# A change to a kernel

A Trainium2 kernel in raw Bass. Each change is traced through the code before it is run; then its result is given, and at the end why.

## The inputs

From the reference program:

~~~python
D_MODEL = 1024
BATCH = 1
SEQ = 512
DEPTH = 1
HEAD_DIM = 64
A_HEADS = 6
A_BRANCHES = ((128, 1), (512, 4), (2048, 16))
B_HEADS = 4
B_KEY_DIM = 32
B_VAL_DIM = 64
B_GATE_RANK = 16
B_GATE_TAU = 16.0
B_CHUNK = 16
C_HEADS = 6
C_BLOCK = 256
C_TOPK = 3
C_QCHUNK = 16
REL_BUCKETS = 32
REL_MAX_DIST = 2048
D_FF = 4 * D_MODEL
EPS = 1e-6
NEG_INF = -1e30
A_WIDTH = A_HEADS * HEAD_DIM
B_QK = B_HEADS * B_KEY_DIM
B_WIDTH = B_HEADS * B_VAL_DIM
C_WIDTH = C_HEADS * HEAD_DIM
MIX_WIDTH = A_WIDTH + B_WIDTH + C_WIDTH
IN_SIZES = (A_WIDTH, A_WIDTH, A_WIDTH, B_QK, B_QK, B_WIDTH, B_WIDTH, B_GATE_RANK, C_WIDTH, C_WIDTH, C_WIDTH)
IN_WIDTH = sum(IN_SIZES)
D_RNN = 1280
RNN_BLOCK = 64
N_RNN_BLOCKS = D_RNN // RNN_BLOCK
CONV_WIDTH = 4
LRU_C = 8.0
N_HEADS_MLA = 16
QK_NOPE = 64
QK_ROPE = 32
V_HEAD = 64
Q_LORA = 384
KV_LORA = 256
ROPE_THETA = 10000.0
Q_BLOCK = 128
D_FF_2 = 2816
FFN_CONV = 3
D_IN = D_RNN + Q_LORA + KV_LORA + QK_ROPE + 2 * D_MODEL
def setup_inputs(seed=0):
    out = dict(first_inputs(seed))
    for name, value in second_inputs(seed + 1).items():
        if name != "x":
            out[name + "_2"] = value
    return out
def setup_inputs(seed=0):
    import zlib
    import numpy as np
    out = dict(_drawn_inputs(seed))
    spreads = {}
    factors = {'norm1_w': 3.622,
     'gla_b_a': 4.137,
     'gla_norm_w': 8.0,
     'norm2_w': 3.366,
     'final_norm_w': 2.829,
     'b_ada_2': 3.409,
     'norm1_g_2': 8.0,
     'conv_b_2': 7.486,
     'b_gate_a_2': 64.0,
     'b_gate_x_2': 64.0,
     'q_norm_g_2': 8.0,
     'w_uq_2': 3.319,
     'kv_norm_g_2': 8.0,
     'norm2_g_2': 8.0,
     'ffn_conv_b_2': 33.593,
     'final_g_2': 7.708}
    for name, (base, spread) in spreads.items():
        noise = np.random.default_rng([zlib.crc32(name.encode()), seed]).standard_normal(out[name].shape)
        drawn = base * np.exp(spread * noise) if base else spread * noise
        out[name] = __import__('jax').numpy.asarray(drawn.astype(out[name].dtype))
    for name, factor in factors.items():
        out[name] = (out[name] * factor).astype(out[name].dtype)
    return out
~~~

## The kernel

This version passes the check below. Parts that the changes do not touch are left out, as marked.

~~~python
import math
from contextlib import ExitStack
import numpy as np
import concourse.bass as bass
from concourse import mybir
F32 = mybir.dt.float32
F32R = mybir.dt.float32r
I32 = mybir.dt.int32
ACT = mybir.ActivationFunctionType
ALU = mybir.AluOpType
AX_X = mybir.AxisListType.X
ds = bass.ds
P = 128
SEQ = 512
D_MODEL = 1024
KT = D_MODEL // P
TB = SEQ // P
EPS = 1e-6
NEG = -1e30
BIG = 3e38
HEAD_DIM = 64
A_HEADS = C_HEADS = 6
A_BRANCHES = ((128, 1), (512, 4), (2048, 16))
B_HEADS, B_KEY, B_VAL, B_RANK, B_TAU = 4, 32, 64, 16, 16.0
# ... lines 25 to 31 left out
PAIRS = (A_HEADS + C_HEADS) // 2
TAB = SEQ + P
GLA_GROUP = 4
GLA_GROUPS = B_VAL // GLA_GROUP
# ... lines 36 to 41 stand in the diff
N_MLA, NOPE, ROPE, VH, Q_LORA, KV_LORA = 16, 64, 32, 64, 384, 256
QKD = NOPE + ROPE
QT, KVT = Q_LORA // P, KV_LORA // P
# ... lines 45 to 59 left out
VEC = {}
# ... lines 61 to 65 left out
        VEC[_name] = _at
# ... lines 67 to 69 left out
SUM_ROWS = P // GLA_GROUP
SUM_GROUPS = SUM_ROWS // B_HEADS
C_HEADSUM = C_STRIP + SEQ
# ... lines 73 to 111 left out
def peeled(eng, n, body):
    body(0)
    repeat(eng, n - 1, lambda i: body(i + 1))
class Steps:
    def __init__(self, eng, sem):
        self.eng, self.sem, self.before, self.k, self.at, self.inside = eng, sem, 0, 0, 0, False
# ... lines 118 to 120 left out
        self.k, self.at, self.per, self.inside = 0, per * i, per, True
    def leave(self, rounds):
        assert self.k == self.per, (self.k, self.per)
        self.before, self.k, self.at, self.inside = self.before + self.per * rounds, 0, 0, False
    def done(self, ins):
        self.k += 1
        ins.then_inc(self.sem, 1)
        self.eng.wait_ge(self.sem, self.at + (self.before + self.k))
class Phase:
    slots = 0
    blocks = 0
    def __init__(self, nb, ks=(KT,), counted=True):
        assert counted or nb % 2 == 0
        self.n0, self.b0, self.nb, self.ks = Phase.slots, Phase.blocks, nb, ks
# ... lines 135 to 138 left out
    def bank(self, b):
        return (self.b0 + b) % 2
def hybrid_stack(nc, io, out):
    Phase.slots = Phase.blocks = 0
    ctx = ExitStack()
    with ctx:
        sems = {}
        def S(name):
            if name not in sems:
                sems[name] = ctx.enter_context(nc.semaphore(name))
            return sems[name]
# ... lines 150 to 154 left out
        def keep(name, shape, dt=F32):
            t = place(name, shape, top[0], dt)
            top[0] += -(-size(shape) // 64) * 64
            return t
        xT = keep("xT", [P, KT, SEQ])
        actH = keep("actH", [P, KT, SEQ], F32R)
        actL = keep("actL", [P, KT, SEQ], F32R)
        Wraw = [keep(f"Wraw{i}", [P, KT, P]) for i in range(2)]
        WH = [keep(f"WH{i}", [P, KT, P], F32R) for i in range(2)]
        WL = [keep(f"WL{i}", [P, KT, P], F32R) for i in range(2)]
# ... lines 165 to 171 stand in the diff
        gainA = keep("gainA", [P, 2, KT])
        nsp = keep("nsp", [P, 3, RT])
        stat = keep("stat", [P, 4, 2, TB])
        astat = keep("astat", [P, 3, 2, TB, 2])
        rstd = keep("rstd", [P, SEQ])
        T = [keep(f"T{i}", [P, SEQ]) for i in range(6)]
# ... lines 178 to 181 left out
        def headsum(u):
            at = C_HEADSUM + SUM_ROWS - B_HEADS * (u + 1)
            return const[:, at:at + SUM_ROWS]
        epsc = const[:, C_EPS:C_EPS + 1]
        def region(specs, start=R):
            made, at = [], start
# ... lines 188 to 205 left out
        UH, UL, adaacc = region([
# ... lines 207 to 220 left out
        ps = ctx.enter_context(nc.psum_tensor("ps", [P, 8, SEQ], F32))
# ... lines 222 to 228 left out
        gOut = Phase(KT)
        gFF = [(Phase(KT, counted=False), Phase(KT, counted=False)) for _ in range(FF_GROUPS)]
        gX = Phase(RT)
# ... lines 232 to 237 left out
        gOut2 = Phase(KT)
# ... lines 239 to 260 left out
        def landed(ph, j, i=0, per=2):
            slot = ph.slot(j)
            k = len([x for x in range(j + 1) if ph.slot(x) == slot])
            return s_raw[slot], i * (16 * loads[ph] * (per // 2)) + (slot_base[ph][slot] + 16 * loads[ph] * k)
# ... lines 265 to 270 stand in the diff
            for other, tiles, split, running in norms:
# ... lines 272 to 279 stand in the diff
        def _(sp):
            def load(n, slot, pieces):
                if not isinstance(n, int) or n >= 2:
# ... lines 283 to 470 left out
        def _(pool):
# ... lines 472 to 480 left out
            def power(name, at=0):
                pool.wait_ge(*N(name, "mean", 1))
                nc.gpsimd.tensor_tensor(rtok[:, at + 1, :], rtok[:, at, :], half[:], ALU.pow).then_inc(S("norm_power"), 1)
            nc.gpsimd.memset(half[:], -0.5).then_inc(S("half_set"), 1)
            nc.gpsimd.memset(ones[:], 1.0).then_inc(S("ones_set"), 1)
# ... lines 486 to 512 left out
            nc.gpsimd.memset(adaacc[:], 0.0).then_inc(S("ada_used"), 1)
            lows(gOut, 2, KT // 2 - 1, first=2)
            def ff_group(o):
                for gi in range(2):
                    for half in range(2):
# ... lines 518 to 523 left out
                        else:
                            low(ph.n0, ph.slot(0))
                            power("n2")
                            low(ph.n0 + 1, ph.slot(1))
                            repeat(pool, KT // 2 - 1, lambda p: body(p + 1))
# ... lines 529 to 536 stand in the diff
            lows(gX, 2, RT // 2 - 1, first=2)
            lows(gGate, 2, KT)
            lows(gLat, 2, (QT + KVT) // 2)
# ... lines 540 to 555 left out
        def _(act):
            own = Steps(act, S("scalar_steps"))
            A = nc.scalar.activation
            def high(ph, j, n, loaded, kts=KT):
                act.wait_ge(*loaded)
                if not isinstance(n, int) or n >= 2:
                    act.wait_ge(s_mm, n - 1)
                slot = ph.slot(j)
                A(WH[slot][:, 0:kts, :], Wraw[slot][:, 0:kts, :], ACT.Copy).then_inc(s_hi, 1)
# ... lines 565 to 570 left out
            def ff_high(ph, j, o, p, at=0):
                per = FF_SLOTS
                sem, v = landed(ph, j)
                high(ph, j, 2 * FF_SLOTS * o + 2 * p + (ph.n0 + j), (sem, 16 * per * o + 16 * p + v))
            def squares(name, tiles, src):
                for k in range(tiles):
                    if k >= 2:
                        act.wait_ge(*N(name, "summed", k - 1))
                    A(T[k % 2][:], src(k), ACT.Square).then_inc(S("norm_squared"), 1)
            def square(name, k, j, there, at=0, acc=5, weight=None):
                act.wait_ge(*there)
                if not isinstance(k, int) or k >= 3:
                    act.wait_ge(*N(name, "added", k - 2))
                A(T[acc if isinstance(k, int) and k == 0 else at + j][:], xT[:, ds(k, 1), :].rearrange("p a t -> p (a t)"),
                  ACT.Square, **({} if weight is None else {"scale": vec[:, ds(k + VEC[weight], 1)]})
                  ).then_inc(N(name, "squared", 0)[0], 1)
            def root(name, sums, dim, dst=None, bank=2):
                act.wait_ge(*N(name, "summed", sums))
                A((rstd if dst is None else dst)[:], ps[:, bank, :], ACT.Sqrt, bias=epsc, scale=1.0 / dim
                  ).then_inc(S("norm_root"), 1)
            def norm_highs(name, tiles, dsts, shift=None):
                for k in range(tiles):
                    act.wait_ge(*N(name, "scaled", k + 1))
# ... lines 594 to 614 left out
            A(T[1][:], T[1][:], ACT.Ln, bias=ones[:, 0:1]).then_inc(S("gla_log"), 1)
# ... lines 616 to 619 left out
            def qk_evac(i, j):
                act.wait_ge(s_mm, 4 * i + (gQK.n0 + j + 1))
                A((qT, kT)[j % 2][:, ds(i + (PAIRS // 2) * (j // 2), 1), :].rearrange("p a t -> p (a t)"),
                  ps[:, gQK.bank(j), :], ACT.Copy).then_inc(s_ev, 1)
# ... lines 624 to 628 left out
            last = PAIRS // 2 - 1
# ... lines 630 to 643 left out
            for v in range(PAIRS):
# ... lines 645 to 649 left out
                A(T[2 + v % 2][:], ps[:, gV.bank(v), :], ACT.Copy).then_inc(s_ev, 1)
# ... lines 651 to 696 left out
            for p in range(PAIRS + 1):
                a_step(p)
            pair_high("a", PAIRS - 1, actH)
# ... lines 700 to 710 stand in the diff
            norm_highs("n2", KT, lambda k: actH[:, k, :])
            A(cact[:], vec[:, VEC["c_2"]:VEC["c_2"] + KT], ACT.Silu).then_inc(S("c_ready"), 1)
            own.done(A(nsp[:, 1, :], vec[:, VEC["lru_param_2"]:VEC["lru_param_2"] + RT], ACT.Abs))
            A(nsp[:, 1, :], nsp[:, 1, :], ACT.Exp, scale=-1.0).then_inc(S("lru_exp"), 1)
            def relu(ph, o, gi, p, j):
# ... lines 716 to 720 left out
                A(T[j][:], ps[:, ph.bank(j), :], ACT.Relu).then_inc(s_ev_act, 1)
# ... lines 722 to 727 left out
            def ff_group(o):
                for gi in range(2):
# ... lines 730 to 743 left out
                    last = o == FF_GROUPS // 2 - 1 and gi == 1
# ... lines 745 to 753 left out
            def final_squares(p, j):
                there = (S("x_added"), 2 * p + (KT * (FF_GROUPS - 1) + j + 1))
                square("n3", 2 * p + j, j, there)
                square("n4", 2 * p + j, j, there, 2, 4, "final_norm_w")
            ff_group(0)
# ... lines 759 to 767 stand in the diff
                return vec[:, ds(t + (VEC[name] + j), 1)]
            def rnn_sigmoids(t, j):
                act.wait_ge(S("rnn_gated"), t + (j + 1))
                if not isinstance(t, int) or t > 0:
# ... lines 772 to 843 left out
            def head_high(s, par):
                sem, v = landed(gHead, par)
                p = (s - par) // 2 if isinstance(s, int) else None
                high(gHead, par, s + gHead.n0, (sem, 64 * p + v) if p is not None else (sem, (s - par) * 32 + v),
# ... lines 848 to 890 left out
            def pm_round(p):
                for j in range(2):
                    sem, v = landed(gPM, 2 + j)
                    high(gPM, j, 2 * p + (gPM.n0 + 2 + j), (sem, 16 * p + v))
# ... lines 895 to 911 left out
            def up_round(p):
                for j in range(2):
                    for h in range(2):
                        sem, v = landed(gUp, 2 * j + 2 + h)
                        high(gUp, h, 4 * p + (gUp.n0 + 2 * j + 2 + h), (sem, 32 * p + v))
# ... lines 917 to 932 left out
            def down_round(i, last=False):
                for j in range(2 * n):
                    if not (last and j >= 2 * n - 2):
                        high(gDown, 2 + j, 2 * n * i + (gDown.n0 + 2 + j), landed(gDown, 2 + j, i, 2 * n), DOWN_KS[(2 + j) % n])
                    if j % n == n - 1:
                        if j // n or not isinstance(i, int) or i > 0:
                            row_tile(2 * i + j // n - 1, 1 - j // n)
                        square("n6", 2 * i + j // n, j // n, (s_ev, 2 * i + (gDown.b0 + j // n + 1)))
# ... lines 941 to 944 left out
            act.wait_ge(*N("n6", "power", 1))
            for t in range(1, TB, 2):
                A(yrow[:, t, :], yrow[:, t, :], ACT.Copy, scale=rtok[:, 1, t:t + 1]).then_inc(S("rows_scaled1"), 1)
        @block.vector
        def _(dve):
            own = Steps(dve, S("vector_steps"))
            V = nc.vector
            def vcol(name, k=0):
                return vec[:, VEC[name] + k:VEC[name] + k + 1]
            def copies(ph, per, rounds, dst, first=0, after=0):
                def body(i):
                    for j in range(per):
                        n = per * i + (ph.n0 + first + j)
                        dve.wait_ge(s_mm, n + 1)
# ... lines 959 to 965 stand in the diff
                    dve.wait_ge(*N(name, "added", k - 1))
                V.tensor_tensor(T[acc][:], T[acc][:], T[at + j][:], ALU.add).then_inc(N(name, "added", 0)[0], 1)
            def adds(ph, name, gate=None, per=1):
                def body(i):
                    for j in range(2):
                        dve.wait_ge(s_mm, 2 * per * i + (ph.n0 + per * (j + 1)))
                        x = xT[:, ds(2 * i + j, 1), :].rearrange("p a t -> p (a t)")
                        if gate is None:
                            V.tensor_tensor(x, ps[:, ph.bank(j), :], x, ALU.add).then_inc(s_ev, 1)
                        else:
                            V.scalar_tensor_tensor(x, ps[:, ph.bank(j), :], mod[:, ds(2 * i + (gate + j), 1)], x,
# ... lines 977 to 986 stand in the diff
            def norm_split(name, tiles, src, gain, dstL, dstH, shift=None, bank=2):
                for k in range(tiles):
                    if k >= 2:
                        low(name, k - 2, dstL, dstH, shift)
                    if k >= 4:
                        dve.wait_ge(*N(name, "low", k - 3))
                    norm_scaled(name, k, src, gain, ps[:, bank, :])
                for k in range(tiles - 2, tiles):
# ... lines 995 to 998 left out
            def norm_parts(name, *args, **kw):
                dve.wait_ge(*N(name, "spread", 1))
                norm_split(name, *args, **kw)
            def low(name, k, dstL, dstH, shift):
                dve.wait_ge(*N(name, "high", k + 1))
# ... lines 1004 to 1009 left out
            for k in range(KT):
# ... lines 1011 to 1013 left out
                if k >= 2:
                    add_square("n1", k - 2, k % 2)
            add_square("n1", KT - 2, 0)
            add_square("n1", KT - 1, 1)
            for g, (at, n) in enumerate(VEC_ROWS):
                dve.wait_ge(S("vec_transposed"), g + 1)
                V.tensor_copy(vec[:, at:at + n], ps[:, 2 + g, 0:n]).then_inc(S("vecs_turned"), 1)
            dve.wait_ge(S("vecs_turned"), len(VEC_GROUPS))
            for par in range(2):
                dve.wait_ge(S(f"x_turned{par}"), KT // 2)
            mean("n1", 1)
            dve.wait_ge(S("tabs_made"), 1)
            dve.wait_ge(S("tables_loaded"), 64)
            for h in range(2):
                q = slice(h * TAB // 2, (h + 1) * TAB // 2)
                V.scalar_tensor_tensor(tabs[:, q], ps[0:2 * PAIRS, 3 + h, 0:TAB // 2], math.sqrt(HEAD_DIM), maskt[:, q],
                                       ALU.mult, ALU.add).then_inc(S("tabs_ready"), 1)
            norm_parts("n1", KT, lambda k: xT[:, k, :], lambda k: vcol("norm1_w", k), lambda k: actL[:, k, :],
# ... lines 1032 to 1037 left out
            V.tensor_scalar(T[0][:], ps[:, 2, :], vcol("gla_b_a"), 0.0, ALU.add, ALU.min).then_inc(S("gla_zmin"), 1)
# ... lines 1039 to 1101 left out
            def logits(pre, lp, s, par, i, z, scale):
# ... lines 1103 to 1105 left out
                V.tensor_tensor_reduce(lp[:, par, off:off + n], ps[:, S_BANK[i], 0:n], z((TB - 1 - i) * P), -scale, BIG,
                                       ALU.add, ALU.min, stat[:, 0, par, i:i + 1]).then_inc(S(pre + "_logits"), 1)
# ... lines 1108 to 1161 left out
                    a_recips(p, TB - 1)
                if p >= 1:
                    a_turned(p - 1, TB - 1)
# ... lines 1165 to 1171 stand in the diff
                       lambda k: actH[:, k, :])
            dve.wait_ge(S("c_ready"), 1)
            sp0, sp1, sp2 = nsp[:, 0, :], nsp[:, 1, :], nsp[:, 2, :]
            dve.wait_ge(S("lru_exp"), 1)
            own.done(V.tensor_scalar(sp0, sp1, 2.0, None, ALU.add))
# ... lines 1177 to 1188 left out
            def ada_chunk(o, gi, half, p, j, h):
                c = 4 * KT * o + 2 * p + (2 * KT * gi + KT * half + j)
                e = 2 * h + j
                nth = KT * o + (KT // 2 * gi + KT // 4 * half)
                q = (p - h) // 2 if isinstance(p, int) else None
                v = 16 * nth + (16 * q if q is not None else (p - h) * 8) + 16
                dve.wait_ge(S(f"ada_loaded{e}"), v)
                dve.wait_ge(S("ada_used"), c + 1)
                q = adaacc[:, ds(ADA_COLS * (4 * o + 2 * gi + half), ADA_COLS)]
                V.scalar_tensor_tensor(q, wada[:, e, :], cact[:, ds(2 * p + j, 1)], q, ALU.mult, ALU.add
                                       ).then_inc(S("ada_used"), 1)
            def by_two(body):
                return lambda q: (body(2 * q, 0), body(2 * q + 1, 1))
            def ff_group(o):
                for gi in range(2):
                    one, two = gFF[gi]
                    def first(p, h, one=one, gi=gi):
# ... lines 1206 to 1215 left out
                            V.tensor_tensor(u(UL), T[2 + j][:], u(UH).bitcast(F32), ALU.subtract).then_inc(S("hid_low"), 1)
                        for j in range(2):
                            ada_chunk(o, gi, 0, p, j, h)
# ... lines 1219 to 1230 stand in the diff
                    (peeled if last else repeat)(dve, KT // 4, by_two(second))
# ... lines 1232 to 1257 stand in the diff
            dve.wait_ge(S("mod_ready"), 2)
            def conv(t, j):
                dve.wait_ge(s_mm, t + (gX.n0 + j + 1))
                y = lambda a: xc[:, ds(t + j, 1), a:SEQ].rearrange("p a t -> p (a t)")
                w = lambda k: vec[:, ds(t + (VEC["conv_w_2"] + RT * k + j), 1)]
                own.done(V.tensor_scalar(y(0), ps[:, gX.bank(j), :], w(CONV_W - 1),
                                         vec[:, ds(t + (VEC["conv_b_2"] + j), 1)], ALU.mult, ALU.add))
# ... lines 1265 to 1312 left out
            def pr_round(i):
                for j in range(2):
                    dve.wait_ge(s_mm, 4 * i + (gPR.n0 + 2 * j + 2))
                    g = gR[:, ds(2 * i + j, 1), :].rearrange("p a t -> p (a t)")
                    V.tensor_tensor(g, ps[:, gPR.bank(j), :], g, ALU.mult).then_inc(s_ev, 1)
# ... lines 1318 to 1335 left out
            dve.wait_ge(*N("nq", "root", 1))
# ... lines 1337 to 1339 left out
            dve.wait_ge(*N("nkv", "root", 1))
# ... lines 1341 to 1343 left out
            dve.wait_ge(*N("nq", "low", QT))
# ... lines 1345 to 1347 left out
            V.tensor_tensor(T[4][NOPE:P, :], ps[NOPE:P, gRope.bank(0), :], CS[NOPE:P, :], ALU.mult).then_inc(s_ev, 1)
# ... lines 1349 to 1386 left out
            def pm_round(i):
                for j in range(2):
                    dve.wait_ge(s_mm, 2 * i + (gPM.n0 + j + 1))
                    m = lambda t: t[:, ds(2 * i + j, 1), :].rearrange("p a t -> p (a t)")
                    if not isinstance(i, int) or i > 0:
                        dve.wait_ge(S("merged_low"), 2 * i + (j - 1))
                    V.tensor_tensor(T[j][:], ps[:, gPM.bank(j), :], m(gM), ALU.mult).then_inc(s_ev, 1)
                    dve.wait_ge(s_ev, 2 * i + (gPM.b0 + j + 1))
                    V.tensor_tensor(T[j][:], T[j][:], m(gR), ALU.add).then_inc(S("merged"), 1)
                for j in range(2):
                    m = lambda t: t[:, ds(2 * i + j, 1), :].rearrange("p a t -> p (a t)")
# ... lines 1398 to 1404 stand in the diff
                       lambda k: actH[:, k, :], shift=lambda k: mod[:, 3 * KT + k:3 * KT + k + 1])
            def ffn_conv(t, j, h, dst, sem):
                dve.wait_ge(s_mm, 2 * t + (gUp.n0 + h + 1))
                w = lambda k: vec[:, ds(t + (VEC[f"ffn_conv_w{k}"] + FT * h), 1)]
                own.done(V.tensor_scalar(dst[:, j, :], ps[:, gUp.bank(h), :], w(FFN_CONV - 1),
                                         vec[:, ds(t + (VEC["ffn_conv_b_2"] + FT * h), 1)], ALU.mult, ALU.add))
                own.done(V.scalar_tensor_tensor(dst[:, j, 1:SEQ], ps[:, gUp.bank(h), 0:SEQ - 1], w(FFN_CONV - 2),
                                                dst[:, j, 1:SEQ], ALU.mult, ALU.add))
                V.scalar_tensor_tensor(dst[:, j, 2:SEQ], ps[:, gUp.bank(h), 0:SEQ - 2], w(FFN_CONV - 3),
                                       dst[:, j, 2:SEQ], ALU.mult, ALU.add).then_inc(S(sem), 1)
# ... lines 1415 to 1429 left out
            def down_round(i):
                for j in range(2):
                    k = 2 * i + j
                    dve.wait_ge(s_mm, 2 * len(DOWN_KS) * i + (gDown.n0 + len(DOWN_KS) * (j + 1)))
                    x = xT[:, ds(k, 1), :].rearrange("p a t -> p (a t)")
                    V.scalar_tensor_tensor(x, ps[:, gDown.bank(j), :], mod[:, ds(2 * i + (5 * KT + j), 1)], x,
                                           ALU.mult, ALU.add).then_inc(s_ev, 1)
                    dve.wait_ge(s_ev, 2 * i + (gDown.b0 + j + 1))
                    if not isinstance(i, int) or i > 0:
                        dve.wait_ge(S("y_turned"), k - 1)
# ... lines 1440 to 1446 stand in the diff
            for t in range(0, TB, 2):
                V.tensor_scalar(yrow[:, t, :], yrow[:, t, :], rtok[:, 1, t:t + 1], None, ALU.mult
                                ).then_inc(S("rows_scaled0"), 1)
        @block.tensor
        def _(pe):
            MM = nc.tensor.matmul
            def three(o, wh, wl, ah, al, first, last):
                MM(o, wh, ah, start=first, stop=False)
                MM(o, wh, al, start=False, stop=False)
                return MM(o, wl, ah, start=False, stop=last)
            def block_product(ph, n, j, q, actin, k0, ready, evac, after=None):
                kts, last = ph.ks[q], q == len(ph.ks) - 1
                slot, bank = ph.slot(len(ph.ks) * j + q), ph.bank(j)
# ... lines 1460 to 1463 left out
                for k in range(kts):
                    if ready is not None:
                        pe.wait_ge(*ready(k0 + k))
                    mm = three(ps[:, bank, :], WH[slot][:, k, :], WL[slot][:, k, :], actin(0, k0 + k), actin(1, k0 + k),
                               q == 0 and k == 0, last and k == kts - 1)
                    if k == kts - 1:
                        mm.then_inc(s_mm, 1)
# ... lines 1471 to 1485 left out
            def mean_square(name, tiles, bank=2):
                for k in range(tiles):
# ... lines 1488 to 1498 stand in the diff
                    mm = MM(ps[:, bank, t * P:(t + 1) * P], rtok[:, at, t:t + 1].to_broadcast([P, P]), ident,
                            start=True, stop=True)
                mm.then_inc(S("norm_spread"), 1)
            def keep_clock(n, bank=7):
# ... lines 1503 to 1510 stand in the diff
            def pair_product(ph, n, actin, ready, evac, order=range(KT), lag=KT):
                for step in range(KT + lag):
                    for j, at in ((0, step), (1, step - lag)):
                        if not 0 <= at < KT:
                            continue
                        if at == 0:
# ... lines 1517 to 1522 left out
                        mm = three(ps[:, ph.bank(j), :], WH[ph.slot(j)][:, k, :], WL[ph.slot(j)][:, k, :], actin(0, k),
                                   actin(1, k), at == 0, at == KT - 1)
                        if at == KT - 1:
                            mm.then_inc(s_mm, 1)
            pe.wait_ge(S("const_loaded"), 16)
            for k in range(KT):
# ... lines 1529 to 1531 left out
                for t in range(TB):
                    mm = nc.tensor.transpose(ps[:, 6 + k % 2, t * P:(t + 1) * P], xn[:, t, k * P:(k + 1) * P], ident)
                mm.then_inc(S("x_transposed"), 1)
            pe.wait_ge(S("vec_loaded"), 16 * sum(len(g) for g in VEC_GROUPS))
# ... lines 1536 to 1542 stand in the diff
                mm = MM(ps[0:2 * PAIRS, 3 + h, 0:TAB // 2], relb[:], onehot[:, h * TAB // 2:(h + 1) * TAB // 2],
                        start=True, stop=True)
            mm.then_inc(S("tabs_made"), 1)
            spread("n1", N("n1", "power", 1))
            n1 = lambda k: N("n1", "low", k + 1)
            pair_product(gB, gB.n0, x_in, n1, lambda j: [], lag=LAG)
# ... lines 1549 to 1551 left out
            MM(ps[:, 2, :], wa2[:], bT[0:B_RANK, NB_B - 1, :], start=True, stop=True).then_inc(S("gla_z"), 1)
            def gla_sums(g, par):
                bank, u = 2 + g // SUM_GROUPS, g % SUM_GROUPS
                def after(k):
# ... lines 1556 to 1558 left out
                    for j in range(GLA_GROUP):
                        mm = MM(ps[SUM_ROWS * j:SUM_ROWS * (j + 1), bank, :], headsum(u), qs[:, par, j, :],
                                start=(u == 0), stop=(u == SUM_GROUPS - 1))
                    mm.then_inc(S("gla_summed"), GLA_GROUP)
                return after
            def turn_sums(b):
                pe.wait_ge(S("gla_out_of_psum"), b + 1)
                for t in range(TB):
                    mm = nc.tensor.transpose(ps[:, 2 + b, t * P:(t + 1) * P], T[b][:, t * P:(t + 1) * P], ident)
                mm.then_inc(S("gla_tokens"), 1)
# ... lines 1569 to 1575 left out
            def turn_values(v):
# ... lines 1577 to 1579 left out
                for t in range(TB):
                    q = slice(t * P, (t + 1) * P)
                    mm = nc.tensor.transpose(ps[:, 5 + v % 2, q], T[2 + v % 2][:, q], ident)
                mm.then_inc(S("v_turned"), 1)
# ... lines 1584 to 1592 left out
            for e in range(2):
                for t in range(TB):
                    mm = nc.tensor.transpose(ps[:, 5 + e, t * P:(t + 1) * P], oTok[:, t, e * P:(e + 1) * P], ident)
                mm.then_inc(S("gla_turned"), 1)
            S_BANK = (3, 4, 2, 3)
            def scores(pre, s, i, q, k):
# ... lines 1599 to 1603 left out
                MM(ps[:, S_BANK[i], 0:n], q(i), k(n), start=True, stop=True).then_inc(S(pre + "_scored"), 1)
            def turn(pre, lp, s, par, i, weighed):
# ... lines 1606 to 1609 left out
                for k in range(i + 1):
                    mm = nc.tensor.transpose(ps[:, 5 + i % 2, k * P:(k + 1) * P],
                                             lp[:, par, off + k * P:off + (k + 1) * P], ident)
                mm.then_inc(S(pre + "_turned"), 1)
            def weigh(pre, pt, s, par, p, v):
# ... lines 1615 to 1617 left out
                for k in range(TB):
                    mm = MM(ps[HEAD_DIM * par:HEAD_DIM * (par + 1), 7, k * P:SEQ], v(k), pt[:, k, k * P:SEQ],
                            start=(k == 0), stop=(k == TB - 1))
                mm.then_inc(S(pre + "_weighted"), 1)
# ... lines 1622 to 1629 left out
            def a_turn(p, i):
                off = i * (i + 1) // 2 * P
                for e in range(2):
# ... lines 1633 to 1637 left out
                    for k in range(i + 1):
                        mm = nc.tensor.transpose(ps[:, a_bank(p, i, e), k * P:(k + 1) * P],
                                                 LP[:, p % 2, e, off + k * P:off + (k + 1) * P], ident)
                    mm.then_inc(S("a_turned"), 1)
            def a_weigh(p):
# ... lines 1643 to 1646 left out
                for k in range(TB):
                    for e in range(2):
                        q = slice(HEAD_DIM * e, HEAD_DIM * (e + 1))
                        mm = MM(ps[q, 7, k * P:SEQ], Vt[:, p, k, q], PT[:, e, k, k * P:SEQ], start=(k == 0), stop=(k == TB - 1))
                mm.then_inc(S("a_weighted"), 1)
# ... lines 1652 to 1665 left out
            pair_product(gOut, gOut.n0, x_in, lambda k: (S("a_low"), k + 1) if k < PAIRS else (S("gla_low"), k + 1 - PAIRS),
                         lambda j: free(gOut.b0 + j), [*range(PAIRS, KT), *range(PAIRS)])
            products(gOut, 2, KT // 2 - 1, x_in, first=2)
            norm_factors("n2")
            n2 = lambda k: N("n2", "low", k + 1)
            def ada_sums(f):
                pe.wait_ge(S("ada_used"), 1 + KT * (f + 1))
                for m in range(f * ADA_COLS // P, (f + 1) * ADA_COLS // P):
                    mm = MM(ps[:, 3, m:m + 1], adaacc[:, m * P:(m + 1) * P], ones[:, 0:1], start=True, stop=True)
                mm.then_inc(S("ada_summed"), 1)
            def ff_group(o):
                for gi in range(2):
                    one, two = gFF[gi]
                    hid = lambda part, k, gi=gi: (UH, UL)[part][:, KT * gi + k, :]
                    blocks = KT * (2 * o + gi)
                    n = 2 * FF_SLOTS * o
                    def first(p, one=one, blocks=blocks, n=n):
                        for j in range(2):
                            block_product(one, 2 * p + (n + one.n0 + j), j, 0, x_in, 0, None,
                                          [(S("hid_relu"), 2 * p + (blocks + j - 1))])
# ... lines 1686 to 1692 stand in the diff
                        for j in range(2):
                            block_product(two, 2 * p + (n + two.n0 + j), j, 0, hid, 0, None,
# ... lines 1695 to 1711 stand in the diff
            def rnn_gate(t, j):
                pe.wait_ge(S(f"rnn_weights{j}"), t * 32 + 64)
                pe.wait_ge(s_ev, t + (gX.b0 + j + 1))
                if not isinstance(t, int) or t > 0:
                    pe.wait_ge(S("rnn_sig"), 2 * t + (2 * j - 2))
                x = xc[:, ds(t + j, 1), :].rearrange("p a t -> p (a t)")
                MM(ps[:, 2 + 2 * j, :], BDa[:, j, :], x, start=True, stop=True)
                MM(ps[:, 3 + 2 * j, :], BDx[:, j, :], x, start=True, stop=True).then_inc(S("rnn_gated"), 1)
# ... lines 1720 to 1741 left out
            pe.wait_ge(*N("nkv", "low", KVT))
            pe.wait_ge(s_ev, gPR.b0 + KT)
            def head_products(s, par):
# ... lines 1745 to 1748 left out
                for k in range(KVT):
                    mm = three(ps[:, 1, :], WH[slot][:, QT + k, :], WL[slot][:, QT + k, :], actH[:, QT + k, :], actL[:, QT + k, :],
                               k == 0, k == KVT - 1)
                mm.then_inc(S("m_kv_made"), 1)
                if not isinstance(s, int) or s > 0:
                    pe.wait_ge(S("m_q_ready"), s)
                for k in range(QT):
                    mm = three(ps[:, 0, :], WH[slot][:, k, :], WL[slot][:, k, :], actH[:, k, :], actL[:, k, :],
                               k == 0, k == QT - 1)
                mm.then_inc(s_mm, 1)
            def head_values(s):
                pe.wait_ge(S("m_k_ready"), s + 1)
                pe.wait_ge(S("m_v_rows"), s + 1)
                for t in range(TB):
                    mm = MM(ps[:, 1, t * VH:(t + 1) * VH], Vf[NOPE:P, t * P:(t + 1) * P], ident[NOPE:P, NOPE:P],
                            start=True, stop=True)
                mm.then_inc(S("m_v_turned"), 1)
# ... lines 1766 to 1806 left out
            def turn_rows(k, par):
# ... lines 1808 to 1810 left out
                for t in range(TB):
                    mm = nc.tensor.transpose(ps[:, 4 + par, t * P:(t + 1) * P], yout[:, par, t * P:(t + 1) * P], ident)
                mm.then_inc(S("y_turned"), 1)
            def down_round(i):
                n = len(DOWN_KS)
                for j in range(2):
                    b = 2 * i + (gDown.b0 + j)
                    for q in range(n):
                        block_product(gDown, 2 * n * i + (gDown.n0 + n * j + q), j, q, y_in, sum(DOWN_KS[:q]),
                                      (lambda k: (S("up_low"), k + 1)) if j == 0 and isinstance(i, int) else None,
                                      [(s_ev, b - 1), (S(("up_gate", "up_value")[j]), FT)])
                        if q == 0 and (j or not isinstance(i, int)):
# ... lines 1823 to 1829 stand in the diff
          "w_ukv_2", "w_proj_rnn_2", "w_proj_mla_2", "w_out_2", "norm2_g_2", "w_up_2", "ffn_conv_w_2", "ffn_conv_b_2",
          "w_down_2", "final_g_2"]
WITHOUT_LAYERS = {"x", "rel_bias", "final_norm_w", "positions_2", "final_g_2"}
# ... lines 1833 to 1850 left out
~~~

## The check

Each version is built for the chip and then run in the instruction-level simulator with its race detector on. The run must end, and the outputs must be finite and agree with the reference within bounds. A version can fail by a data race, a semaphore race, a deadlock, NaN or inf, wrong values, a read of memory that it has not written, or a refusal by the build. The simulator fills memory that was never written with NaN and refuses most reads of bytes that still belong to an earlier tile.

## Change 1, to the kernel above

~~~diff
--- before.py
+++ after.py
@@ -36,6 +36,7 @@
 FF_GROUPS = 4 * D_MODEL // D_MODEL
 ADA_COLS = 6 * D_MODEL // KT
 ADA_DEEP = 4
+ADA_LATE = 5
 D_RNN, RNN_BLOCK, CONV_W, LRU_C = 1280, 64, 4, 8.0
 RT = D_RNN // P
 LOG_TERMS = tuple(range(17, 0, -2))
@@ -165,7 +166,7 @@
         const = keep("const", [P, N_CONST])
         ones = keep("ones", [P, P])
         half = keep("half", [P, TB])
-        rtok = keep("rtok", [P, 4, TB])
+        rtok = keep("rtok", [P, 6, TB])
         vec = keep("vec", [P, N_VEC])
         cact = keep("cact", [P, KT])
         mod = keep("mod", [P, 6 * KT])
@@ -265,6 +266,8 @@
         norms = [("n1", KT, 1, 1), ("n2", KT, 1, 1), ("n3", KT, 0, 1), ("n4", KT, 1, 1), ("nq", QT, 1, 0),
                  ("nkv", KVT, 1, 0), ("n5", KT, 1, 1), ("n6", KT, 0, 1)]
         def N(name, kind, v):
+            if kind in ("mean", "power", "spread"):
+                name = {"n3": "n4", "n4": "n3"}.get(name, name)
             apart = kind in ("squared", "added")
             if name == "n4" and apart:
                 return S("n4_" + kind), v
@@ -272,8 +275,8 @@
                 if other == name:
                     return S("norm_" + kind), v
                 if other != "n4" or not apart:
-                    v += {"root": 1 - running, "mean": running, "power": running, "spread": running, "squared": tiles, "added": (tiles - 1) * running, "summed": 1 if running else tiles,
-                          "done": tiles * (1 - split)}.get(kind, tiles * split)
+                    v += {"root": 1 - running, "mean": running, "power": running, "spread": running, "squared": tiles, "added": (tiles - 2) * running,
+                          "started": running, "summed": 1 if running else tiles, "done": tiles * (1 - split)}.get(kind, tiles * split)
         FF_SLOTS = 2 * KT
         block = ctx.enter_context(nc.Block())
         @block.sync
@@ -529,8 +532,8 @@
             for o in range(FF_GROUPS // 2):
                 ff_group(o)
             lows(gX, 2, 1)
+            power("n4", 2)
             power("n3")
-            power("n4", 2)
             pool.wait_ge(S("ada_used"), 1 + 2 * KT * FF_GROUPS)
             nc.gpsimd.memset(BDa[:], 0.0).then_inc(S("bd_cleared"), 1)
             nc.gpsimd.memset(BDx[:], 0.0).then_inc(S("bd_cleared"), 1)
@@ -700,11 +703,13 @@
             def out_squares(name, ph, next_high):
                 def body(i, last=False):
                     for j in range(2):
-                        if last:
-                            next_high(j)
-                        else:
+                        if last and j == 0:
+                            next_high(0)
+                        elif not last:
                             high(ph, 2 + j, 2 * i + (ph.n0 + 2 + j), landed(ph, 2 + j, i))
                         square(name, 2 * i + j, j, (s_ev, 2 * i + (ph.b0 + j + 1)))
+                    if last:
+                        next_high(1)
                 peeled(act, KT // 2 - 1, body)
                 body(KT // 2 - 1, True)
             out_squares("n2", gOut, lambda j: ff_high(gFF[0][0], j, 0, 0))
@@ -759,9 +764,10 @@
             for j in range(2):
                 ff_high(gFF[0][0], j, 1, 0)
             ff_group(1)
-            for j in range(2):
-                high(gX, j, gX.n0 + j, landed(gX, j))
-                final_squares(KT // 2 - 1, j)
+            high(gX, 0, gX.n0, landed(gX, 0))
+            final_squares(KT // 2 - 1, 0)
+            final_squares(KT // 2 - 1, 1)
+            high(gX, 1, gX.n0 + 1, landed(gX, 1))
             act.wait_ge(S("mod_ready"), 1)
             norm_highs("n4", KT, lambda k: actH[:, k, :], lambda k: mod[:, k:k + 1])
             def bias_at(name, t, j):
@@ -959,7 +965,7 @@
                         V.tensor_copy(dst(i, j), ps[:, ph.bank(first + j), :]).then_inc(s_ev, 1)
                 repeat(dve, rounds, body)
             def add_square(name, k, j, at=0, acc=5):
-                if isinstance(k, int) and k == 0:
+                if isinstance(k, int) and k in (0, KT - 1):
                     return
                 dve.wait_ge(*N(name, "squared", k + 1))
                 if not isinstance(k, int) or k >= 2:
@@ -977,10 +983,12 @@
                                                    ALU.mult, ALU.add).then_inc(s_ev, 1)
                         add_square(name, 2 * i + j, j)
                 return body
-            def mean(name, bank=2, at=0):
+            def mean(name, bank=2):
+                dve.wait_ge(*N(name, "started", 1))
+                own.done(V.tensor_scalar(rtok[:, 4, :], ps[:, bank, 0:TB], 1.0 / D_MODEL, EPS, ALU.mult, ALU.add))
                 dve.wait_ge(*N(name, "summed", 1))
-                V.tensor_scalar(rtok[:, at, :], ps[:, bank, 0:TB], 1.0 / D_MODEL, EPS, ALU.mult, ALU.add
-                                ).then_inc(S("norm_mean"), 1)
+                V.scalar_tensor_tensor(rtok[:, 0, :], ps[:, bank, TB:2 * TB], 1.0 / D_MODEL, rtok[:, 4, :], ALU.mult, ALU.add
+                                       ).then_inc(S("norm_mean"), 1)
             def norm_scaled(name, k, src, gain, by):
                 V.scalar_tensor_tensor(T[2 + k % 4][:], src(k), gain(k), by, ALU.mult, ALU.mult
                                        ).then_inc(S("norm_scaled"), 1)
@@ -1165,7 +1173,8 @@
             for p in range(PAIRS + 1):
                 a_step(p)
             pair_low("a", PAIRS - 1, actL, actH)
-            peeled(dve, KT // 2, adds(gOut, "n2"))
+            peeled(dve, KT // 2 - 1, adds(gOut, "n2"))
+            adds(gOut, "n2")(KT // 2 - 1)
             dve.wait_ge(s_ev, gOut.b0 + KT)
             mean("n2")
             norm_parts("n2", KT, lambda k: xT[:, k, :], lambda k: vcol("norm2_w", k), lambda k: actL[:, k, :],
@@ -1219,12 +1228,16 @@
                     (repeat if o or gi else peeled)(dve, KT // 4, by_two(first))
                     last = o == FF_GROUPS // 2 - 1 and gi == 1
                     def second(p, h, two=two, gi=gi, last=last):
+                        final = last and p == KT // 2 - 1
                         for j in range(2):
+                            if final:
+                                ada_chunk(o, gi, 1, p, j, h)
                             dve.wait_ge(s_mm, 2 * FF_SLOTS * o + 2 * p + (two.n0 + j + 1))
                             x = xT[:, ds(2 * p + j, 1), :].rearrange("p a t -> p (a t)")
                             dve.wait_ge(S("x_added"), KT * (2 * o + gi)) if gi or not isinstance(o, int) or o else None
                             V.tensor_tensor(x, ps[:, two.bank(j), :], x, ALU.add).then_inc(S("x_added"), 1)
-                            ada_chunk(o, gi, 1, p, j, h)
+                            if not final:
+                                ada_chunk(o, gi, 1, p, j, h)
                             if last:
                                 add_square("n3", 2 * p + j, j)
                                 add_square("n4", 2 * p + j, j, 2, 4)
@@ -1232,26 +1245,35 @@
             ff_group(0)
             ff_group(1)
             dve.wait_ge(S("x_added"), KT * FF_GROUPS)
-            mean("n3")
-            dve.wait_ge(*N("n3", "power", 1))
-            own.done(V.tensor_tensor(rtok[:, 2, :], rtok[:, 1, :], rtok[:, 1, :], ALU.mult))
-            dve.wait_ge(*N("n4", "summed", 1))
-            own.done(V.tensor_tensor(rtok[:, 2, :], ps[:, 4, 0:TB], rtok[:, 2, :], ALU.mult))
-            V.tensor_scalar(rtok[:, 2, :], rtok[:, 2, :], 1.0 / D_MODEL, EPS, ALU.mult, ALU.add).then_inc(S("norm_mean"), 1)
-            dve.wait_ge(S("ada_summed"), 2 * FF_GROUPS)
-            own.done(V.tensor_tensor(mod[:], ps[:, 3, 0:6 * KT], vec[:, VEC["b_ada_2"]:VEC["b_ada_2"] + 6 * KT], ALU.add))
+            def modulation(a, b):
+                return V.tensor_tensor(mod[:, a:b], ps[:, 3, a:b], vec[:, VEC["b_ada_2"] + a:VEC["b_ada_2"] + b], ALU.add)
+            first = 3 * ADA_COLS // P
+            dve.wait_ge(S("ada_summed"), 3)
+            own.done(modulation(0, first))
             own.done(V.scalar_tensor_tensor(gainA[:, 0, :], mod[:, KT:2 * KT], 1.0,
                                             vec[:, VEC["norm1_g_2"]:VEC["norm1_g_2"] + KT], ALU.add, ALU.mult))
             V.tensor_tensor(gainA[:, 0, :], gainA[:, 0, :], vec[:, VEC["final_norm_w"]:VEC["final_norm_w"] + KT], ALU.mult
                             ).then_inc(S("mod_ready"), 1)
             dve.wait_ge(S("mod_ready"), 1)
-            dve.wait_ge(*N("n4", "power", 1))
-            V.tensor_tensor(rtok[:, 3, :], rtok[:, 3, :], rtok[:, 1, :], ALU.mult).then_inc(S("n4_scale"), 1)
-            dve.wait_ge(*N("n3", "spread", 1))
+            dve.wait_ge(*N("n3", "started", 1))
+            own.done(V.tensor_scalar(rtok[:, 4, :], ps[:, 2, 0:TB], 1.0 / D_MODEL, EPS, ALU.mult, ALU.add))
+            own.done(V.tensor_scalar(rtok[:, 5, :], rtok[:, 4, :], EPS, None, ALU.mult))
+            dve.wait_ge(*N("n4", "started", 1))
+            own.done(V.scalar_tensor_tensor(rtok[:, 5, :], ps[:, 4, 0:TB], 1.0 / D_MODEL, rtok[:, 5, :], ALU.mult, ALU.add))
+            dve.wait_ge(*N("n3", "summed", 1))
+            own.done(V.scalar_tensor_tensor(rtok[:, 5, :], ps[:, 2, TB:2 * TB], EPS / D_MODEL, rtok[:, 5, :], ALU.mult, ALU.add))
+            dve.wait_ge(*N("n4", "summed", 1))
+            V.scalar_tensor_tensor(rtok[:, 2, :], ps[:, 4, TB:2 * TB], 1.0 / D_MODEL, rtok[:, 5, :], ALU.mult, ALU.add
+                                   ).then_inc(S("norm_mean"), 1)
+            V.scalar_tensor_tensor(rtok[:, 0, :], ps[:, 2, TB:2 * TB], 1.0 / D_MODEL, rtok[:, 4, :], ALU.mult, ALU.add
+                                   ).then_inc(S("norm_mean"), 1)
+            dve.wait_ge(*N("n4", "spread", 1))
             norm_split("n4", KT, lambda k: xT[:, k, :], lambda k: gainA[:, 0, k:k + 1], lambda k: actL[:, k, :],
                        lambda k: actH[:, k, :], shift=lambda k: mod[:, k:k + 1], bank=4)
-            dve.wait_ge(*N("n4", "spread", 1))
+            dve.wait_ge(*N("n3", "spread", 1))
             own.done(V.tensor_copy(rstd[:], ps[:, 2, :]))
+            dve.wait_ge(S("ada_summed"), 2 * FF_GROUPS)
+            own.done(modulation(first, 6 * KT))
             V.scalar_tensor_tensor(gainA[:, 1, :], mod[:, 4 * KT:5 * KT], 1.0,
                                    vec[:, VEC["norm2_g_2"]:VEC["norm2_g_2"] + KT], ALU.add, ALU.mult
                                    ).then_inc(S("mod_ready"), 1)
@@ -1398,7 +1420,8 @@
                     dve.wait_ge(S("merged_high"), 2 * i + (j + 1))
                     V.tensor_tensor(m(actL), T[j][:], m(actH).bitcast(F32), ALU.subtract).then_inc(S("merged_low"), 1)
             peeled(dve, KT // 2, pm_round)
-            peeled(dve, KT // 2, adds(gOut2, "n5", 2 * KT))
+            peeled(dve, KT // 2 - 1, adds(gOut2, "n5", 2 * KT))
+            adds(gOut2, "n5", 2 * KT)(KT // 2 - 1)
             dve.wait_ge(s_ev, gOut2.b0 + KT)
             mean("n5")
             norm_parts("n5", KT, lambda k: xT[:, k, :], lambda k: gainA[:, 1, k:k + 1], lambda k: actL[:, k, :],
@@ -1440,7 +1463,8 @@
                     V.tensor_scalar(yout[:, j, :], x, vec[:, ds(2 * i + (VEC["final_g_2"] + j), 1)], None, ALU.mult
                                     ).then_inc(S("y_scaled"), 1)
                     add_square("n6", k, j)
-            peeled(dve, KT // 2, down_round)
+            peeled(dve, KT // 2 - 1, down_round)
+            down_round(KT // 2 - 1)
             mean("n6")
             dve.wait_ge(S("rows_turned"), KT)
             dve.wait_ge(*N("n6", "power", 1))
@@ -1488,11 +1512,16 @@
                     pe.wait_ge(*N(name, "squared", k + 1))
                     MM(ps[:, bank, :], ones[:], T[k % 2][:], start=(k == 0), stop=(k == tiles - 1)
                        ).then_inc(S("norm_summed"), 1)
-            def norm_sum(name, acc=5, bank=2):
-                pe.wait_ge(*N(name, "added", KT - 1))
+            def norm_columns(k, bank, at):
                 for t in range(TB):
-                    mm = MM(ps[:, bank, t:t + 1], T[acc][:, t * P:(t + 1) * P], ones[:, 0:1], start=True, stop=True)
-                mm.then_inc(S("norm_summed"), 1)
+                    mm = MM(ps[:, bank, at + t:at + t + 1], T[k][:, t * P:(t + 1) * P], ones[:, 0:1], start=True, stop=True)
+                return mm
+            def sum_first(name, acc=5, bank=2):
+                pe.wait_ge(*N(name, "added", KT - 2))
+                norm_columns(acc, bank, 0).then_inc(S("norm_started"), 1)
+            def sum_last(name, last=1, bank=2):
+                pe.wait_ge(*N(name, "squared", KT))
+                norm_columns(last, bank, TB).then_inc(S("norm_summed"), 1)
             def spread(name, ready, bank=2, at=1):
                 pe.wait_ge(*ready)
                 for t in range(TB):
@@ -1503,8 +1532,9 @@
                 for _ in range(n):
                     MM(ps[:, bank, 0:P], ident, ones[:], start=True, stop=True)
             def norm_factors(name):
-                keep_clock(13)
-                norm_sum(name)
+                sum_first(name)
+                keep_clock(4)
+                sum_last(name)
                 keep_clock(5)
                 spread(name, N(name, "power", 1))
                 keep_clock(7)
@@ -1536,7 +1566,8 @@
             for g, (at, n) in enumerate(VEC_ROWS):
                 nc.tensor.transpose(ps[:, 2 + g, 0:n], vrows[0:n, g, :], ident[0:n, 0:n]).then_inc(S("vec_transposed"), 1)
             pe.wait_ge(S("ones_set"), 1)
-            norm_sum("n1", bank=1)
+            sum_first("n1", bank=1)
+            sum_last("n1", bank=1)
             pe.wait_ge(S("tables_loaded"), 64)
             pe.wait_ge(S("vecs_turned"), len(VEC_GROUPS))
             for h in range(2):
@@ -1686,7 +1717,7 @@
                     pair_product(one, n + one.n0, x_in, n2, lambda j: [(S("x_added"), blocks - 1 + j) if blocks
                                                                        else (s_ev, gOut.b0 + KT - 1 + j)],
                                  lag=KT if blocks else LAG)
-                    if blocks:
+                    if blocks and blocks // KT * 2 - 1 < ADA_LATE:
                         ada_sums(blocks // KT * 2 - 1)
                     repeat(pe, KT // 2 - 1, lambda p: first(p + 1))
                     def second(p, two=two, hid=hid, blocks=blocks, n=n):
@@ -1695,17 +1726,20 @@
                                           [(S("x_added"), 2 * p + (blocks + j - 1))])
                     pair_product(two, n + two.n0, hid, lambda k: (S("hid_low"), blocks + k + 1),
                                  lambda j: [(S("hid_relu"), blocks + KT - 1 + j)])
-                    ada_sums(blocks // KT * 2)
+                    if blocks // KT * 2 < ADA_LATE:
+                        ada_sums(blocks // KT * 2)
                     repeat(pe, KT // 2 - 1, lambda p: second(p + 1))
             ff_group(0)
             ff_group(1)
-            keep_clock(13)
-            norm_sum("n3")
-            norm_sum("n4", 4, 4)
-            ada_sums(2 * FF_GROUPS - 1)
-            spread("n4", (S("n4_scale"), 1), 4, 3)
+            sum_first("n3")
+            sum_first("n4", 4, 4)
+            sum_last("n3")
+            sum_last("n4", 3, 4)
+            ada_sums(ADA_LATE)
+            spread("n4", N("n4", "power", 1), 4, 3)
+            for f in range(ADA_LATE + 1, 2 * FF_GROUPS):
+                ada_sums(f)
             spread("n3", N("n3", "power", 1))
-            keep_clock(7)
             n4 = lambda k: N("n4", "low", k + 1)
             pair_product(gX, gX.n0, x_in, n4, lambda j: [(S("x_added"), KT * FF_GROUPS - 1 + j)], lag=LAG)
             products(gX, 2, RT // 2 - 1, x_in, first=2)
@@ -1823,7 +1857,8 @@
                             turn_rows(2 * i + j - 1, 1 - j)
             peeled(pe, KT // 2, down_round)
             turn_rows(KT - 1, 1)
-            norm_sum("n6")
+            sum_first("n6")
+            sum_last("n6")
 INPUTS = ["x", "norm1_w", "w_in", "gla_w_a2", "gla_b_a", "gla_norm_w", "w_out", "norm2_w", "w_ff1", "w_ff2", "rel_bias",
           "final_norm_w", "c_2", "positions_2", "w_ada_2", "b_ada_2", "norm1_g_2", "w_in_2", "conv_w_2", "conv_b_2",
           "w_gate_a_2", "b_gate_a_2", "w_gate_x_2", "b_gate_x_2", "lru_param_2", "q_norm_g_2", "w_uq_2", "kv_norm_g_2",
~~~

### Trace

1. Hunks in order.
 - `ADA_LATE = 5`; `rtok` goes from 4 to 6 rows of TB.
 - `N` swaps n3 and n4 for mean, power and spread; "added" becomes tiles-2; "started" is new.
 - Pool: `power("n4", 2)` now precedes `power("n3")`.
 - ScalarE: `out_squares` and the n4 prologue move the second weight split behind both squares.
 - VectorE: `add_square` skips k = KT-1. `mean` reads PSUM in two parts. Callers peel their last round. The last ada chunks move. The n3/n4 arithmetic and `mod` are split.
 - TensorE: `norm_sum` becomes `sum_first` (columns 0:4) and `sum_last` (columns 4:8). The late ada sums change.

2. `rtok` row growth: 2*4*4 = 32 bytes per partition, from 64 to 96, which `keep` rounds to 128, so 64 bytes more are taken. Likely closed.

3. Does the swap in `N` match issue order? For mean, n4 maps to n3's place and gives 3; n3 gives 4. VectorE writes `rtok[:, 2, :]` with increment 3, then `rtok[:, 0, :]` with increment 4. Pool waits 3 then 4, and TensorE spreads n4 (3), then n3 (4). Started and summed are not swapped: TensorE issues n3 then n4 in both, so the values are 3 and 4. The orders agree.

4. Added counts with KT = 8: k = 0 and k = 7 return, k = 1..6 increment six times, and `sum_first` waits for KT-2 = 6. `square` at k = 3 waits added 1, at k = 6 added 4, at k = 7 added 5; the slot T[1] last held k = 5, consumed by add 5. k = 7 lands in T[1], or in T[3] for n4 (`at` = 2), and `sum_last` reads 1 and 3 after `squared` 8. Every tile is summed once.

5. Is k = 7 a Python int in each caller? n1 passes KT-1. n2, n5 and n6 call the last body with KT//2-1. In the last FF half, `peeled(dve, 2, by_two(second))` gives p = 0, 1 as ints, and then `repeat(dve, 1, ...)` gives 2, 3. Whether a single trip stays an int is in left-out lines; nothing is concluded from it.

6. T reuse: T[3], T[4], T[5] are next written by `norm_scaled` of n4, behind `N("n4","spread",1)`. The spread follows both first and last sums on TensorE, whose matmuls complete in program order by the Trainium skill's TensorE page. This closes.

7. Arithmetic of n4: the old factor is r*(S4*r²/D + eps)^-0.5 with r² = 1/(m+eps). The new base is S4/D + eps*(m+eps). Row 4 holds s_a/D + eps, row 5 becomes eps times that, then S4a/D, eps*s_b/D and S4b/D are added. This is equal. Dependent writes pass through `own.done`, so same-engine reads wait for completion.

8. Ada sums: f = 0; then 1, 2; then 3, 4 run inside the groups; 5 and 6 fail `< ADA_LATE`. The tail runs 5, then 6, 7: eight increments. `first` = 3*768/128 = 18, covering f = 0..2, so `ada_summed` 3 is right. gainA[0] reads mod 8:16 and the shift reads 0:8, both below 18. The second part waits for 8.

9. Deadlock? ScalarE's split of gX block 1 waits behind the squares, which wait for `x_added` 32. VectorE's add depends on FF products alone. Pool's lows then pass and `power` waits for the mean, which needs only TensorE's sums. TensorE's `ada_sums(7)` needs `ada_used` 65, all from earlier VectorE chunks. No cycle appears in printed lines.

10. PSUM banks in `mean`. VectorE: `dve.wait_ge(*N(name, "started", 1))`, then it reads `ps[:, bank, 0:TB]`. TensorE: `sum_first` increments `norm_started`, then in `norm_factors` four matmuls go to bank 7, then `sum_last` waits only for `N(name, "squared", KT)` and writes `ps[:, bank, TB:2 * TB]`. For n2 both are bank 2, all 128 partitions: VectorE reads bytes 0:16 of the bank and TensorE writes bytes 16:32. Does anything hold the write behind the read? The squared count comes from ScalarE, whose k = 7 square depends on `s_ev` and added 5, not on this read. `norm_mean` comes after both. Nothing orders them.

11. Do disjoint columns make it safe? The Trainium skill's PSUM page states that a TensorE write and a VectorE read on one bank × quadrant collide even at disjoint columns, and asks for guarding by bank. So disjoint bytes do not close it. The old `norm_sum` had a single group whose read followed it, so the conflict is new.

12. First occurrence: n1 uses bank 1, `sum_first("n1", bank=1)` then immediately `sum_last("n1", bank=1)`. VectorE reaches `mean` after `x_turned` counts; the visible waits do not order its read behind `sum_last`, nor `sum_last` behind its read. If all squares are already done there, four small matmuls follow the started increment at once, right where VectorE reads.

13. Same pattern in n3/n4: VectorE reads bank 2 columns 0:4 and bank 4 columns 0:4 after started 3 and 4, while `sum_last("n3")` and `sum_last("n4", 3, 4)` write those banks behind ScalarE's squares. Also `modulation(0, first)` reads bank 3 columns 0:18 after `ada_summed` 3, while `ada_sums(ADA_LATE)` writes columns 30:36 behind conditions already met (`ada_used` 49). These too are unordered.

14. Weighing: counts, values and T reuse hold, and no cycle is found. The open fault is the unordered sharing of one PSUM bank by TensorE writes and VectorE reads, met first at n1 or n2 and repeated in every running norm. It touches no common bytes, so a detector looking only at bytes would let it through; the forecast is that the bank conflict is reported. The one-trip `repeat` is a lesser uncertainty.

Verdict before the run: it fails with a data race (chance of passing: 42 in 100).

### Result

The version failed with a data race.

~~~text
PsumBankConflict: PSUM bank conflict (core 0): DVE READ(ps) and the earlier PE WRITE(ps) both use PSUM bank 1, partitions 0-31, and nothing orders them: the earlier instruction is PE instruction #44 and engine DVE is only synchronized with PE instructions through #40.
Prior Instruction I-7060 :  PE Matmult out=[dt.float32@ps_set+519:[[4096, 128], [1, 1]]] in=[dt.float32@ones_59_set:[[128, 128], [1, 1]], dt.float32@T1_71_set+384:[[512, 128], [1, 128]]] start_tensor_calc=True stop_tensor_calc=True tile_size=(128, 128) tile_position=(0, 0)  update:S[norm_summed]++1
Current Instruction I-4278 : DVE TensorScalarPtr wait:S[norm_started]>=1 out=[dt.float32@rtok_61_set+16:[[24, 128], [1, 4]]] in=[dt.float32@ps_set+512:[[4096, 128], [1, 4]], 0.0009765625, 0.000001] op0=AluOpType.mult reverse0=False op1=AluOpType.add reverse1=False apply_transpose=False is_tensor_scalar_addr=False is_scalar_tensor_tensor=False is_tensor_tensor_scan=False negate_second_output=False  update:S[vector_steps]++1
~~~

## Trying a fix

Steps 10 to 13 found this. PE instruction #44 is `sum_last` for n1 (bank 1, column 7); I-4278 is the read in `mean`, ordered only through #40, `norm_started`. TensorE must wait for the read. That wait also holds `ada_sums(ADA_LATE)` behind `modulation(0, first)`.

~~~diff
--- before.py
+++ after.py
@@ -277,5 +277,6 @@
                 if other != "n4" or not apart:
                     v += {"root": 1 - running, "mean": running, "power": running, "spread": running, "squared": tiles, "added": (tiles - 2) * running,
-                          "started": running, "summed": 1 if running else tiles, "done": tiles * (1 - split)}.get(kind, tiles * split)
+                          "started": running, "begun": running, "summed": 1 if running else tiles,
+                          "done": tiles * (1 - split)}.get(kind, tiles * split)
         FF_SLOTS = 2 * KT
         block = ctx.enter_context(nc.Block())
@@ -986,5 +987,7 @@
             def mean(name, bank=2):
                 dve.wait_ge(*N(name, "started", 1))
-                own.done(V.tensor_scalar(rtok[:, 4, :], ps[:, bank, 0:TB], 1.0 / D_MODEL, EPS, ALU.mult, ALU.add))
+                V.tensor_scalar(rtok[:, 4, :], ps[:, bank, 0:TB], 1.0 / D_MODEL, EPS, ALU.mult, ALU.add
+                                ).then_inc(S("norm_begun"), 1)
+                dve.wait_ge(*N(name, "begun", 1))
                 dve.wait_ge(*N(name, "summed", 1))
                 V.scalar_tensor_tensor(rtok[:, 0, :], ps[:, bank, TB:2 * TB], 1.0 / D_MODEL, rtok[:, 4, :], ALU.mult, ALU.add
@@ -1257,8 +1260,12 @@
             dve.wait_ge(S("mod_ready"), 1)
             dve.wait_ge(*N("n3", "started", 1))
-            own.done(V.tensor_scalar(rtok[:, 4, :], ps[:, 2, 0:TB], 1.0 / D_MODEL, EPS, ALU.mult, ALU.add))
+            V.tensor_scalar(rtok[:, 4, :], ps[:, 2, 0:TB], 1.0 / D_MODEL, EPS, ALU.mult, ALU.add
+                            ).then_inc(S("norm_begun"), 1)
+            dve.wait_ge(*N("n3", "begun", 1))
             own.done(V.tensor_scalar(rtok[:, 5, :], rtok[:, 4, :], EPS, None, ALU.mult))
             dve.wait_ge(*N("n4", "started", 1))
-            own.done(V.scalar_tensor_tensor(rtok[:, 5, :], ps[:, 4, 0:TB], 1.0 / D_MODEL, rtok[:, 5, :], ALU.mult, ALU.add))
+            V.scalar_tensor_tensor(rtok[:, 5, :], ps[:, 4, 0:TB], 1.0 / D_MODEL, rtok[:, 5, :], ALU.mult, ALU.add
+                                   ).then_inc(S("norm_begun"), 1)
+            dve.wait_ge(*N("n4", "begun", 1))
             dve.wait_ge(*N("n3", "summed", 1))
             own.done(V.scalar_tensor_tensor(rtok[:, 5, :], ps[:, 2, TB:2 * TB], EPS / D_MODEL, rtok[:, 5, :], ALU.mult, ALU.add))
@@ -1522,4 +1529,5 @@
             def sum_last(name, last=1, bank=2):
                 pe.wait_ge(*N(name, "squared", KT))
+                pe.wait_ge(*N(name, "begun", 1))
                 norm_columns(last, bank, TB).then_inc(S("norm_summed"), 1)
             def spread(name, ready, bank=2, at=1):
~~~

Each first read increments `norm_begun`, counted 1 to 6 in norm order, and `sum_last` waits for it; VectorE reaches each read without needing `sum_last`, so no cycle appears. The n3 read follows the completed `modulation(0, first)`, so the late ada writes to bank 3 are ordered too. Remaining risks are one more semaphore, a wait in left-out lines, and the one-trip `repeat` of step 5; a pass is likelier than not. Chance of passing: 84 in 100.

The patched version passed the check.

The run confirms the added wait, the counts of `norm_begun`, the semaphore budget and the absence of a deadlock; the patched version was not run on a chip. It cures the fault. It gives up the overlap of each last sum with the first read, and for n3 the last sum also waits behind `modulation(0, first)`. Writing each last sum to another bank is another possible cure for the norms; alone it would not order the accesses to bank 3. The n3/n4 hunks were not tested alone.

## Why change 1 failed

The Trainium skill's PSUM page has the rule that decides: guard by bank and 32-partition quadrant, not by address. Before the change, each norm's only read of its sum waited for "summed", and the read of bank 3 waited for all of `ada_summed`. A chip would be harmed if the accesses overlap in time: the page measures such collisions at disjoint columns with wrong read data. That overlap is not run here.

The trace in hindsight. The forecast was right. Steps 10 and 11 decided it, and step 12 named the pair reported. Step 9 is false where it says that VectorE's add depends on FF products alone: in the final round `ada_chunk` comes before the add and waits for `ada_loaded` and `ada_used`, and earlier `add_square` calls wait for ScalarE's squares. Its count of 65 also includes one increment from Pool's memset of `adaacc`. Neither slip bears on the reported fault. The result settles step 14's "n1 or n2" as n1, and that the detector goes by bank, since it reported disjoint columns. Step 5's doubt about the one-trip `repeat` rests on left-out lines; the failing run does not settle it, and the pass of the patched version fits a plain integer. Step 13's further conflicts, banks 2 and 4 in n3/n4 and bank 3 in `modulation`, were not reached by the failing run; the patched version orders them through `norm_begun`.

To carry over. When a PSUM result is split so that one engine may read the first part while TensorE still writes the second, check that the parts lie in different banks or in different 32-partition quadrants, or that a wait separates them; disjoint columns of one bank and quadrant do not suffice.
